# A change to a kernel

A Trainium2 kernel in raw Bass. Each change is traced through the code before it is run; then its result is given, and at the end why.

## The inputs

From the reference program:

~~~python
D_MODEL = 1024
BATCH = 1
SEQ = 256
DEPTH = 2
DEC_BATCH = 8
DEC_SEQ = 8
PAST_LEN = 2048
PAGE_SIZE = 128
N_MIXERS = 2
N_RWKV = (DEPTH + 1) // 2
N_CONV = DEPTH // 2
N_META = 16
HEAD_DIM = 64
N_HEADS = D_MODEL // HEAD_DIM
D_DECAY_LORA = 64
D_AAA_LORA = 64
D_GATE_LORA = 160
D_FF = 2816
CONV_W = 3
RMS_EPS = 1e-6
GN_EPS = 64e-5
kernel_name = "rwkv7_shortconv_macaron_hybrid_step"
_drawn_inputs = setup_inputs
def setup_inputs(seed: int = 0) -> dict:
    key = jax.random.key(seed)
    ks = iter(jax.random.split(key, 48))
    f32 = jnp.float32
    def nrm(shape, s):
        return jax.random.normal(next(ks), shape, f32) * s
    def unif(shape, lo, hi):
        return jax.random.uniform(next(ks), shape, f32, lo, hi)
    D, H, N, F = D_MODEL, N_HEADS, HEAD_DIM, D_FF
    return {
        'x_prompt': nrm((BATCH, SEQ, D), 1.0),
        'x_sample': nrm((DEC_BATCH, DEC_SEQ, D), 1.0),
        'state_wkv': nrm((N_RWKV, DEC_BATCH, H, N, N), 0.1),
        'state_shift': nrm((N_RWKV, DEC_BATCH, D), 1.0),
        'state_conv': nrm((N_CONV, DEC_BATCH, CONV_W - 1, D), 0.5),
        'meta': nrm((N_META, D), 1.0),
        'ffn_norm': 1.0 + nrm((DEPTH, 2, D), 0.01),
        'ffn_w_gu': nrm((DEPTH, 2, D, 2 * F), D ** -0.5),
        'ffn_w_down': nrm((DEPTH, 2, F, D), F ** -0.5),
        'mix_norm': 1.0 + nrm((DEPTH, D), 0.01),
        'final_norm': 1.0 + nrm((D,), 0.01),
        'rk_mu': unif((N_RWKV, 6, D), 0.0, 1.0),
        'rk_w_rkv': nrm((N_RWKV, 3, D, D), D ** -0.5),
        'rk_w0': unif((N_RWKV, D), -6.5, -1.5),
        'rk_w1': nrm((N_RWKV, D, D_DECAY_LORA), D ** -0.5),
        'rk_w2': nrm((N_RWKV, D_DECAY_LORA, D), 0.1 * D_DECAY_LORA ** -0.5),
        'rk_a0': nrm((N_RWKV, D), 0.1),
        'rk_a1': nrm((N_RWKV, D, D_AAA_LORA), D ** -0.5),
        'rk_a2': nrm((N_RWKV, D_AAA_LORA, D), 0.5 * D_AAA_LORA ** -0.5),
        'rk_g1': nrm((N_RWKV, D, D_GATE_LORA), D ** -0.5),
        'rk_g2': nrm((N_RWKV, D_GATE_LORA, D), D_GATE_LORA ** -0.5),
        'rk_k_k': 0.85 + nrm((N_RWKV, D), 0.05),
        'rk_k_a': 1.0 + nrm((N_RWKV, D), 0.05),
        'rk_r_k': -0.04 + nrm((N_RWKV, H, N), 0.05),
        'rk_ln_w': 1.0 + nrm((N_RWKV, D), 0.01),
        'rk_ln_b': nrm((N_RWKV, D), 0.01),
        'rk_w_o': nrm((N_RWKV, D, D), D ** -0.5),
        'sc_w_in': nrm((N_CONV, D, 3 * D), D ** -0.5),
        'sc_conv_w': nrm((N_CONV, CONV_W, D), CONV_W ** -0.5),
        'sc_w_out': nrm((N_CONV, D, D), D ** -0.5),
    }
def setup_inputs(seed=0):
    import zlib
    import numpy as np
    out = dict(_drawn_inputs(seed))
    spreads = {}
    factors = {'ffn_norm': 5.433,
     'mix_norm': 2.946,
     'final_norm': 5.824,
     'rk_w1': 8.0,
     'rk_w2': 8.0,
     'rk_ln_w': 8.0,
     'rk_ln_b': 8.0}
    for name, (base, spread) in spreads.items():
        noise = np.random.default_rng([zlib.crc32(name.encode()), seed]).standard_normal(out[name].shape)
        drawn = base * np.exp(spread * noise) if base else spread * noise
        out[name] = __import__('jax').numpy.asarray(drawn.astype(out[name].dtype))
    for name, factor in factors.items():
        out[name] = (out[name] * factor).astype(out[name].dtype)
    return out
~~~

## The kernel

This version passes the check below. Parts that the changes do not touch are left out, as marked.

~~~python
from contextlib import ExitStack
import concourse.bass as bass
from concourse import mybir
ALU = mybir.AluOpType
ACT = mybir.ActivationFunctionType
AX_X = mybir.AxisListType.X
F32 = mybir.dt.float32
F32R = mybir.dt.float32r
P = 128
D = 1024
KT = D // P
FF = 2816
FT = FF // P
META, SEQ, SEQS, STEPS = 16, 256, 8, 8
TP = META + SEQ
T = TP + SEQS * STEPS
HEADS, HD = 16, 64
PAIRS = HEADS // 2
C = 32
PAD = C - TP % C
TS = PAD + T
CHUNKS = TS // C
PCHUNKS = (PAD + TP) // C
SCH = CHUNKS - PCHUNKS
SPC = C // STEPS
# ... lines 26 to 33 left out
V_W0, V_A0, V_KK, V_KA, V_RK, V_LNW, V_LNB = range(13, 20)
V_CONV = 20
V_OMKA = 23
NVEC = 24
K_ONES = 0
K_BLOCK = 128
K_EYE = 256
# ... lines 41 to 44 left out
K_SEQROW = K_SEQCOL + SPC * C
K_SELT = K_SEQROW + SPC
NCONST = K_SELT + P * PAIRS
def build_program(nc, x_dram, vec_dram, const_dram, shift_dram, conv_dram, wkv_dram, gu_dram, down_dram,
                  mix_dram, wo_dram, scin_dram, scout_dram, blockeye_dram, y_out, wkvp_out, wkvs_out, shift_out,
                  convo_out, zt_dram, tt_dram):
    with ExitStack() as ctx:
        def sem(name):
            return ctx.enter_context(nc.semaphore(name))
        PS = ctx.enter_context(nc.psum_tensor("psum", [P, 8, 512], F32))
        top = [0]
        def at(name, shape, dt=F32, start=None):
            size = 4
            for n in shape[1:]:
                size *= n
            start = -(-top[0] // 32) * 32 if start is None else start
            t = nc.alloc_sbuf_tensor_at(name, shape, dt, offset=base + start)
            if start + size > top[0]:
                top[0] = start + size
            return t
# ... lines 65 to 70 left out
        vec = at("vec", [P, KT, NVEC])
        con = at("con", [P, NCONST])
        spare = at("spare", [P, 8])
        cin = at("cin", [P, KT * 2 * SEQS])
        shin = at("shin", [P, KT * SEQS])
        stage = at("stage", [P, KT, 2 + 2 * SEQS])
        shst = at("shst", [P, KT, 1 + SEQS])
        e_start = -(-top[0] // 32) * 32
        tmp = [at(f"tmp{i}", [P, TS]) for i in range(8)]
# ... lines 80 to 88 left out
        hlo = at("h_lo", [P, FT, T], F32R)
        vy = at("vy", [P, PAIRS, TS], start=a_start)
        xx = at("xx", [P, KT, T], start=a_start)
        m1 = a_start + 4 * PAIRS * TS
# ... lines 93 to 99 stand in the diff
        bk = at("bk", [P, PAIRS, CHUNKS, 2, C], start=o2)
        ohi = at("o_hi", [P, KT, T], F32R, start=o2)
        olo = at("o_lo", [P, KT, T], F32R, start=o2 + 4 * KT * T)
        o3 = o2 + 8 * PAIRS * TS
        z = at("z", [P, 2, PAIRS, CHUNKS, C], start=o3)
        sw = at("sw", [P, PAIRS, TS], start=o3)
        mixed_a = at("mixed_a", [P, KT, T], start=o3 + 4 * PAIRS * TS)
        fac = at("fac", [P, PAIRS, TS], start=o3 + 4 * PAIRS * TS)
        o4 = o3 + 8 * PAIRS * TS
# ... lines 109 to 114 stand in the diff
        thi = at("t_hi", [P, 2, T], F32R, start=acc_start)
        tlo = at("t_lo", [P, 2, T], F32R, start=iv + 4 * C * C + 2048)
        q = x_start
        uv = [at(f"uv{i}", [P, PAIRS, HD], start=q + (0, 2048, 16384)[i]) for i in range(3)]
# ... lines 119 to 128 left out
        us = at("us", [P, KT, SEQS, 2 + STEPS], start=o3 + 4 * KT * (2 + SEQ))
        cv = at("cv", [P, KT, SEQ + SEQS * STEPS], start=a_start)
# ... lines 131 to 186 left out
        def split_dve(dve, half, par, tiles):
            n = tiles * P
            dve.wait_ge(hi_ready, 2 * half + par + 1)
            dve.tensor_tensor(wlo[par][:, :n], raw[par][:, :n], whi[par][:, :n].bitcast(F32),
                              ALU.subtract).then_inc(lo_ready, 1)
# ... lines 192 to 205 left out
        def res_dve(dve, q, m, par, alpha, ps, ready, split=True):
            if q:
                c = RCOL[q]
                dve.wait_ge(slot_used, ready)
                dve.scalar_tensor_tensor(out=x[:, m, c:], in0=ps[:, :T - c], scalar=alpha, in1=x[:, m, c:],
                                         op0=ALU.mult, op1=ALU.add).then_inc(x_new, 1)
            if q in SPLITS:
                ver, g, c = SPLITS[q]
                dve.wait_ge(x_new, 8 * q + m + 1 if q else 8)
                dve.tensor_scalar(tmp[4 + par][:, :T - c], x[:, m, c:], vec[:, m, g:g + 1], None,
                                  ALU.mult).then_inc(xg_ready, 1)
        def res_dve_after(dve, q, m, par, first):
# ... lines 218 to 221 left out
            else:
                dve.wait_ge(acc_done, 8 * q + m)
                dve.tensor_tensor(acc[:, :T - c], acc[:, :T - c], tmp[6 + par][:, :T - c],
                                  ALU.add).then_inc(acc_done, 1)
            if q in SPLITS:
                ver, g, c = SPLITS[q]
                dve.wait_ge(xhi_ready, 8 * ver + m + 1)
                dve.tensor_tensor(xlo[:, m, :T - c], tmp[4 + par][:, :T - c],
                                  xhi[:, m, :T - c].bitcast(F32), ALU.subtract).then_inc(xlo_ready, 1)
        def res_act(act, q, m, par, m_is_two_on=True):
# ... lines 232 to 235 left out
            act.activation(tmp[6 + par][:, :T - c], x[:, m, c:], ACT.Square).then_inc(sq_ready, 1)
# ... lines 237 to 240 left out
        def norm_pe(pe, q, norm, n):
            pe.wait_ge(acc_done, 8 * q + 8)
            pe.matmul(PS[:, 6, :n], con[:, K_ONES:K_ONES + P], acc[:, :n], start=True, stop=True).then_inc(ss_done, 1)
# ... lines 244 to 329 left out
        def ffn_dve(dve, f):
# ... lines 331 to 333 left out
            def gu_slot(i, par, tiles, first=False):
# ... lines 335 to 339 left out
                dve.tensor_tensor(tmp[0][:, :n], PS[:, 2 * par, :n], rstd[:, :n], ALU.mult).then_inc(gate_scaled, 1)
                dve.tensor_tensor(tmp[2][:, :n], PS[:, 2 * par + 1, :n], rstd[:, :n], ALU.mult).then_inc(scaled, 1)
# ... lines 342 to 345 left out
                dve.tensor_tensor(tmp[3][:, :n], tmp[1][:, :n], tmp[2][:, :n], ALU.mult).then_inc(h_ready, 1)
                dve.wait_ge(hhi_ready, FT * f + s + 1)
                dve.tensor_tensor(hlo[:, bass.ds(s, 1), :n], tmp[3][:, :n], hhi[:, bass.ds(s, 1), :n].bitcast(F32),
                                  ALU.subtract).then_inc(hlo_ready, 1)
# ... lines 350 to 373 left out
        o_ready = sem("o_ready")
        ohi_ready = sem("ohi_ready")
        olo_ready = sem("olo_ready")
# ... lines 377 to 379 left out
        def link(dve, ins):
            line[0] += 1
            ins.then_inc(dve_line, 1)
            dve.wait_ge(dve_line, line[0])
# ... lines 384 to 393 left out
        def project_pe(pe, name, q, n, olo_base):
            first = stream[name][0]
            for s in range(4):
                pe_slot_wait(pe, first + s)
                pe.wait_ge(x_new, 8 * q + 2 * s - 2)
                if s == 0:
                    pe.wait_ge(scaled, SCALED_BEFORE[name])
                    if name == "wo":
                        pe.wait_ge(mix_evac, MIX_GROUPS - 4)
                banks = ((2 * s) % 4, (2 * s + 1) % 4)
                for k in range(KT):
                    if s == 0:
                        pe.wait_ge(olo_ready, olo_base + k + 1)
# ... lines 407 to 433 left out
        def conv_act(act):
            d = CONV
            first, ub = stream["scin"][0], used_base("scin")
            for s in range(12):
# ... lines 438 to 440 left out
                if s >= 8:
                    for m in (2 * (s - 8), 2 * (s - 8) + 1):
                        act.wait_ge(o_ready, KT + m + 1)
                        act.activation(ohi[:, m, :TN], tmp[2 + m % 2][:, :TN], ACT.Copy).then_inc(ohi_ready, 1)
            project_act(act, "scout", 5)
        TN = SEQ + SEQS * STEPS
        def conv_dve(dve):
# ... lines 448 to 450 left out
            for s in range(12):
# ... lines 452 to 456 left out
                if s < 8:
                    f = s
                    link(dve, dve.tensor_tensor(tmp[0][:, :n], PS[:, 2 * (s % 2), :n], rstd[:, :n], ALU.mult))
                    dve.tensor_tensor(tmp[2][:, :n], PS[:, 2 * (s % 2) + 1, :n], rstd[:, :n], ALU.mult).then_inc(scaled, 1)
# ... lines 461 to 474 left out
                else:
                    ms_ = (2 * (s - 8), 2 * (s - 8) + 1)
                    link(dve, dve.tensor_tensor(tmp[0][:, :TN], PS[:, 2 * (s % 2), 2:n], rstd[:, 2:n], ALU.mult))
                    dve.tensor_tensor(tmp[1][:, :TN], PS[:, 2 * (s % 2) + 1, 2:n], rstd[:, 2:n], ALU.mult).then_inc(scaled, 1)
                    dve.wait_ge(scaled, d["scaled"] + s + 3)
                    for m in ms_:
                        dve.tensor_tensor(tmp[2 + m % 2][:, :TN], tmp[m % 2][:, :TN], cv[:, m, :],
                                          ALU.mult).then_inc(o_ready, 1)
                    split_dve(dve, first // 2 + (s + 2) // 2, s % 2, BIG)
                    for m in ms_:
                        dve.wait_ge(ohi_ready, KT + m + 1)
                        dve.tensor_tensor(olo[:, m, :TN], tmp[2 + m % 2][:, :TN], ohi[:, m, :TN].bitcast(F32),
                                          ALU.subtract).then_inc(olo_ready, 1)
# ... lines 488 to 494 left out
        def final_dve(dve):
            norm_dve(dve, 6, TN)
            for k in range(KT):
                dve.scalar_tensor_tensor(out=cv[:, k, :], in0=x[:, k, 16:], scalar=vec[:, k, V_FINAL:V_FINAL + 1],
                                         in1=rstd[:, :TN], op0=ALU.mult, op1=ALU.mult).then_inc(y_ready, 1)
        y_ready = sem("y_ready")
        MIX_GROUPS = 27
# ... lines 502 to 518 left out
        YC = PAD + 14
        NY = TS - YC
# ... lines 521 to 525 left out
        mix_evac = sem("mix_evac")
# ... lines 527 to 550 left out
        rk_kept = sem("rk_kept")
# ... lines 552 to 558 left out
        inv_stored = [sem(f"inv_stored{i}") for i in range(2)]
        tt_loaded = [sem(f"tt_loaded{i}") for i in range(2)]
        shift_ready = sem("shift_ready")
        def mix_sp(sp):
# ... lines 563 to 579 left out
            sp.wait_ge(z_stored, 16 * HEADS)
            sp.dma_start(gt[1][0:HEADS, :], zt_dram[0].rearrange("h s t -> h (s t)")).then_inc(g_loaded, 16)
            sp.dma_start(gt[1][HEADS:SMALLS, :], zt_dram[9:].rearrange("c h s t -> (c h) (s t)")).then_inc(g_loaded, 16)
# ... lines 583 to 586 left out
            def load_inverses(i):
                c = ORDER[i]
                sp.wait_ge(inv_stored[0], 16) if 1 <= c < 9 else sp.wait_ge(inv_stored[1], 32)
                if i >= 2:
                    sp.wait_ge(u_done, 2 * (i - 1))
                for hh in range(2):
                    sp.dma_start(ttc[i % 2][HD * hh:HD * hh + C, :, :],
                                 tt_dram[c].rearrange("(p two) s t -> two s p t", two=2)[hh]).then_inc(tt_loaded[i % 2], 16)
# ... lines 595 to 597 left out
            def store_state(k):
                sp.wait_ge(seq_ready, k + 1)
                sp.dma_start(wkvs_out[k], s0s[k // SPC][:, k % SPC].rearrange("p a b -> p (a b)")).then_inc(seq_stored, 16)
            sp.wait_ge(inv_small, 2 * (BLK - 2) + 1)
            sp.dma_start(tt_dram[0].rearrange("h s t -> h (s t)"), gt[1][0:HEADS, :]).then_inc(inv_stored[1], 16)
            sp.dma_start(tt_dram[9:].rearrange("c h s t -> (c h) (s t)"), gt[1][HEADS:SMALLS, :]).then_inc(inv_stored[1], 16)
# ... lines 604 to 611 left out
            sp.dma_start(tt_dram[1:9].rearrange("c h s t -> (c h) (s t)"), gt[0][:, :]).then_inc(inv_stored[0], 16)
# ... lines 613 to 615 left out
            for i in range(2, CHUNKS):
# ... lines 617 to 619 left out
            store_state(SEQS - 1)
            sp.wait_ge(st_ready, 2 * PCHUNKS + 1)
            sp.dma_start(wkvp_out, st[PCHUNKS % 2][:].rearrange("p a b -> p (a b)")).then_inc(final_stored, 16)
            sp.wait_ge(seq_stored, 16 * SEQS)
            load_slot(sp, "wo", 2)
        SMALLS = (1 + SCH) * HEADS
# ... lines 626 to 628 left out
        seq_ready = sem("seq_ready")
# ... lines 630 to 639 left out
        y_evac = sem("y_evac")
        turn_done = sem("turn_done")
        vy_padded = sem("vy_padded")
        v_turned = sem("v_turned")
        kv_turned = sem("kv_turned")
        bk_turned = sem("bk_turned")
        sa_done = sem("sa_done")
        xt_ready = sem("xt_ready")
# ... lines 648 to 654 stand in the diff
            norm_pe(pe, 1, 1, T)
            group = [0]
            def open_group():
                g = group[0]
                group[0] += 1
                if 2 <= g < R_GROUP + 2:
                    pe.wait_ge(mix_evac, g - 1)
# ... lines 662 to 665 left out
                elif g == V_GROUP:
                    pe.wait_ge(rk_kept, 1)
                elif V_GROUP < g < GATE_GROUP:
                    pe.wait_ge(mix_evac, g - 5)
                elif g == GATE_GROUP:
                    pe.wait_ge(z_ready, 14)
                elif g > GATE_GROUP:
                    pe.wait_ge(mix_evac, g - 6)
# ... lines 674 to 733 left out
            def sum_rk(p):
# ... lines 735 to 737 left out
                pe.matmul(PS[0:HEADS, 0, :T], con[:, K_SEL + 16 * p:K_SEL + 16 * p + 16], tmp[p % 2][:, RD],
                          start=(p == 0), stop=(p == PAIRS - 1)).then_inc(rk_sum, 1)
            def turn_bk(p):
                if p:
                    pe.wait_ge(kv_turned, p)
                for c in range(CHUNKS):
                    for hh in range(2):
                        rows = slice(HD * hh, HD * hh + HD)
                        last = pe.matmul(PS[rows, 2 + c // 8, (c % 8) * HD:(c % 8 + 1) * HD],
                                         bk[rows, p, c, :, :].rearrange("p h t -> p (h t)"),
                                         con[rows, K_EYE:K_EYE + HD], start=True, stop=True)
                last.then_inc(bk_turned, 1)
            for p in range(PAIRS):
# ... lines 751 to 755 left out
                for c in range(CHUNKS):
                    for hh in range(2):
                        rows = slice(HD * hh, HD * hh + HD)
                        last = pe.matmul(PS[rows, Z_BANKS[p % 2] + c // 8, (c % 8) * 64:(c % 8) * 64 + 64],
                                         bk[rows, p, c, :, :].rearrange("p h t -> p (h t)"),
                                         ar[rows, :, p, c * C:c * C + C], start=True, stop=True)
# ... lines 762 to 769 left out
            project(10, XG, True, True)
            for s in range(4):
                project(11 + s, XV, s == 0)
            pe_slot_wait(pe, MIXB + 15)
# ... lines 774 to 788 stand in the diff
                    pe.wait_ge(gn_used, p - 1)
# ... lines 790 to 795 stand in the diff
        yc_ready = sem("yc_ready")
        yc_sq = sem("yc_sq")
        var_done = sem("var_done")
        gn_root = sem("gn_root")
# ... lines 800 to 802 left out
        def chain_pe(pe, gate_group):
            def x_out(p, hh):
                return PS[HD * hh:HD * hh + C, p // 4, (p % 4) * HD:(p % 4 + 1) * HD]
            def uv_of(i):
                c = ORDER[i]
                return uv[c % 3] if c < PCHUNKS else uvs[c - PCHUNKS]
            def turn_v(i):
                c = ORDER[i]
                if i:
                    pe.wait_ge(v_turned, i)
                else:
                    pe.wait_ge(vy_padded, 1)
                    pe.wait_ge(mix_evac, 19)
                    pe.wait_ge(z_ready, 16)
                for p in range(PAIRS):
                    for hh in range(2):
                        rows = slice(HD * hh, HD * hh + HD)
                        eye = con[rows, K_EYE:K_EYE + HD]
                        if c:
                            last = pe.matmul(PS[rows, 6, p * HD:p * HD + HD], vy[rows, p, (c - 1) * C:(c + 1) * C], eye,
                                             start=True, stop=True)
                        else:
                            last = pe.matmul(PS[HD * hh + C:HD * hh + 2 * C, 6, p * HD:p * HD + HD], vy[rows, p, 0:C], eye,
                                             start=True, stop=True)
                last.then_inc(turn_done, 1)
            def couple_v(i, p, hh):
                rows = slice(HD * hh + C, HD * hh + 2 * C)
                pe.matmul(x_out(p, hh), z[rows, 0, p, ORDER[i], :], uv_of(i)[rows, p, :],
                          start=(p % 4 == 0), stop=False, skip_group_check=True)
            def step_x(i, g):
# ... lines 833 to 835 left out
                else:
                    pe.wait_ge(xt_ready, c - PCHUNKS + 1)
# ... lines 838 to 846 left out
            def step_u(i, g):
                pe.wait_ge(tt_loaded[i % 2], 32 * (i // 2 + 1))
                pe.wait_ge(xs_ready, 2 * i + g + 1)
                if i == 0:
                    pe.wait_ge(mix_evac, 22)
# ... lines 852 to 855 left out
                if i + 1 < CHUNKS:
                    pe.wait_ge(v_turned, i + 2)
# ... lines 858 to 878 left out
            def state_rows(s):
                pe.wait_ge(s0_loaded[s], 16 * SPC)
                if s == 0:
                    pe.wait_ge(mix_evac, 23)
                for p in range(PAIRS):
                    for q in range(SPC):
                        lo = (PCHUNKS + s) * C + q * STEPS
                        for hh in range(2):
                            rows = slice(HD * hh, HD * hh + HD)
                            out = PS[rows, 4 + s, p * HD:p * HD + HD].rearrange("p (h t) -> p h t", h=2)
                            last = pe.matmul(out[:, :, q * STEPS:q * STEPS + STEPS], s0s[s][rows, q, p, :],
                                             ar[rows, :, p, lo:lo + STEPS], start=(p == 0 and q == 0), stop=False,
                                             skip_group_check=True)
                last.then_inc(sa_done, 1)
            def read_out(i):
# ... lines 894 to 896 left out
                if c < PCHUNKS and i >= 1:
                    pe.wait_ge(y_evac, i)
                for p in range(PAIRS):
                    for hh in range(2):
                        rows = slice(HD * hh, HD * hh + HD)
                        if c < PCHUNKS:
                            out = PS[rows, 7, p * C:p * C + C]
                            pe.matmul(out, st[c % 2][rows, p, :], ar[rows, 1, p, c * C:c * C + C],
                                      start=True, stop=False, skip_group_check=True)
                        else:
                            out = PS[rows, 4 + c - PCHUNKS, p * HD + C:p * HD + HD]
                        last = pe.matmul(out, uv_of(i)[rows, p, :], z[rows, 1, p, c, :],
                                         start=False, stop=True, skip_group_check=True)
                last.then_inc(y_done, 1)
# ... lines 911 to 919 stand in the diff
                        last = pe.matmul(PS[rows, Q_BANK[k], p * HD:p * HD + HD], kvm[k % 2][rows, p, :],
# ... lines 921 to 931 stand in the diff
            gate_group(2)
            gate_group(4)
            turn_v(1)
            gate_group(6)
            pe.wait_ge(v_turned, 1)
            pe.wait_ge(mix_evac, 21)
            for p in range(PAIRS):
                for hh in range(2):
                    couple_v(0, p, hh)
            for s in range(SCH):
                state_rows(s)
            for i in range(CHUNKS):
                step_x(i, 0)
                step_x(i, 1)
                if i + 2 < CHUNKS:
                    turn_v(i + 2)
                step_u(i, 0)
# ... lines 949 to 961 stand in the diff
            def split(k):
                split_act(act, (MIXB + k) // 2, k % 2, BIG, mix_out, LAST_GROUP[k - 2] + 1)
            def x_hi_tile(ver, k):
# ... lines 965 to 974 left out
            def evac(g, outs):
# ... lines 976 to 982 left out
                last.then_inc(mix_evac, 1)
            def take_kk(g):
                act.wait_ge(mix_out, g + 1)
                for j in range(2):
                    act.activation(ar[:, 0, 2 * g + j, PAD:], PS[:, BANKS[g] + j, PAD:TS], ACT.Copy,
                                   scale=vec[:, 2 * g + j, V_KK:V_KK + 1]).then_inc(kk_ready, 1)
            def factors(s):
                act.wait_ge(mix_evac, 11 + s)
                act.wait_ge(xlo_ready, 8 * XA + KT)
                for m in (2 * s, 2 * s + 1):
                    act.activation(fac[:, m, :].rearrange("p (c t) -> p c t", t=C), bk[:, m, :, 0, :], ACT.Identity,
                                   scale=vec[:, m, V_KA:V_KA + 1], bias=vec[:, m, V_OMKA:V_OMKA + 1]).then_inc(fac_ready, 1)
            def square_kk(p):
# ... lines 996 to 998 left out
                act.activation(tmp[SQUARES[p]][:, RD], ar[:, 0, p, PAD:], ACT.Square).then_inc(kk_sq, 1)
# ... lines 1000 to 1029 left out
            act.activation(tmp[0][:, :T], PS[:, 0, :T], ACT.Tanh).then_inc(mix_evac, 1)
            act.wait_ge(mix_evac, 5)
# ... lines 1032 to 1035 left out
            act.activation(tmp[1][:, :T], PS[:, 2, :T], ACT.Copy).then_inc(mix_evac, 1)
            act.wait_ge(mix_evac, 6)
# ... lines 1038 to 1044 left out
            for s in range(4):
                evac(10 + s, [(bk[:, m, :, 0, :], ACT.Sigmoid, vec[:, m, V_A0:V_A0 + 1], True) for m in (2 * s, 2 * s + 1)])
                factors(s)
                if s == 1:
                    act.wait_ge(kk_max, 1)
                    act.activation(tmp[3][0:HEADS, :T], tmp[3][0:HEADS, :T], ACT.Sqrt).then_inc(kk_root, 1)
# ... lines 1051 to 1057 left out
            for lo, hi, first, step in ((0, PCHUNKS, C - 1, C), (PCHUNKS, PCHUNKS + SEQS, PCHUNKS * C + STEPS - 1, STEPS)):
# ... lines 1059 to 1064 left out
            for p in range(PAIRS):
# ... lines 1066 to 1070 left out
                act.activation(bk[:, p, 8:].rearrange("p c h t -> p (c h t)"), PS[:, 3, :(CHUNKS - 8) * HD], ACT.Copy)\
                    .then_inc(kv_turned, 1)
            act.wait_ge(rk_sum, PAIRS)
            act.activation(rks[:, :], PS[0:HEADS, 0, :T], ACT.Copy).then_inc(rk_kept, 1)
# ... lines 1075 to 1078 left out
            act.activation(tmp[1][:, :T], PS[:, BANKS[G_GROUP] + 1, :T], ACT.Sigmoid).then_inc(mix_evac, 1)
            act.wait_ge(mix_evac, 15)
            act.wait_ge(lora_in, 1)
            act.activation(thi[:, 0, :], tmp[0][:, :T], ACT.Copy).then_inc(lora_hi, 1)
            act.activation(thi[:, 1, :], tmp[1][:, :T], ACT.Copy).then_inc(lora_hi, 1)
            for s in range(4):
                split(13 + s)
# ... lines 1086 to 1096 stand in the diff
            for p in range(PAIRS):
                act.wait_ge(o_ready, p + 1)
                act.activation(ohi[:, p, :NY], tmp[2 + p % 4][:, :NY], ACT.Copy).then_inc(ohi_ready, 1)
            act.wait_ge(final_stored, 16)
            project_act(act, "wo", 2)
        def chain_act(act, take_gate, split):
            def take_v(i):
# ... lines 1104 to 1106 left out
                if c == 0:
                    for hh in range(2):
                        rows = slice(HD * hh + C, HD * hh + 2 * C)
                        last = act.activation(uv[0][rows, :, :], src[rows], ACT.Copy)
                    last.then_inc(v_turned, 1)
                else:
                    if 3 <= c < PCHUNKS:
                        act.wait_ge(y_done, POS[c - 3] + 1)
                    dst = uv[c % 3] if c < PCHUNKS else uvs[c - PCHUNKS]
                    act.activation(dst[:, :, :], src, ACT.Copy).then_inc(v_turned, 1)
            def mask(k):
                if k >= 2:
                    act.wait_ge(q_done, k - 1)
                act.activation(kvm[k % 2][:], bk[:, :, PCHUNKS + k // SPC].rearrange("p a h t -> p a (h t)"), ACT.Copy,
                               scale=con[:, K_SEQROW + k % SPC:K_SEQROW + k % SPC + 1]).then_inc(kvm_ready, 1)
# ... lines 1122 to 1132 left out
            for i in range(CHUNKS):
# ... lines 1134 to 1141 left out
                for g in range(2):
                    act.wait_ge(u_done, 2 * i + g + 1)
                    dst = uv[c % 3] if c < PCHUNKS else uvs[c - PCHUNKS]
# ... lines 1145 to 1147 left out
                if i + 2 < CHUNKS:
                    take_v(i + 2)
                if 1 <= i <= SEQS:
                    mask(i - 1)
        def mix_pool(pool):
            seqs = slice(TP, T, STEPS)
            for k in range(KT):
                pool.wait_ge(hc_ready, k + 1)
                pool.tensor_tensor(xx[:, k, 1:], hc[:, k, :T - 1], hc[:, k, 1:], ALU.subtract).then_inc(xx_all, 1)
                pool.tensor_scalar(xx[:, k, 0:1], hc[:, k, 0:1], -1.0, None, ALU.mult)
# ... lines 1158 to 1167 stand in the diff
            dve.tensor_copy(bass.AP(gt[1], 0, [[C * C, SMALLS], [C + 1, C]]), one[0:SMALLS, 0:1].to_broadcast([SMALLS, C]))\
                .then_inc(inv_small, 1)
            dve.tensor_copy(bass.AP(gt[0], 0, [[C * C, P], [C + 1, C]]), one[:, 0:1].to_broadcast([P, C])).then_inc(inv_large, 1)
            def blocks(first, rows, cols):
                return bass.AP(gt[1], first, [[C * C, SMALLS], [BLK * (C + 1), 2], rows, cols])
            for i in range(C - 2):
# ... lines 1174 to 1179 left out
                if small:
# ... lines 1181 to 1184 left out
                    dve.tensor_tensor(os, blocks(rs, [C, rs], [0, ns]), blocks(rs * C + rs + 1, [0, rs], [1, ns]),
                                      ALU.mult).then_inc(inv_small, 1)
                dve.wait_ge(inv_large, 2 * i + 1)
                dve.tensor_tensor(o, g[:, 0:r, r:r + 1].to_broadcast([P, r, n]),
                                  g[:, r:r + 1, r + 1:].to_broadcast([P, r, n]), ALU.mult).then_inc(inv_large, 1)
                if small:
                    dve.wait_ge(inv_small, 2 * i + 2)
                    dve.tensor_tensor(blocks(rs + 1, [C, rs], [1, ns]), blocks(rs + 1, [C, rs], [1, ns]), os,
                                      ALU.add).then_inc(inv_small, 1)
                dve.wait_ge(inv_large, 2 * i + 2)
                dve.tensor_tensor(g[:, 0:r, r + 1:], g[:, 0:r, r + 1:], o, ALU.add).then_inc(inv_large, 1)
        def mix_dve(dve):
# ... lines 1197 to 1199 left out
            def mixed(ver, k):
                if ver not in AHEAD:
                    dve.wait_ge(xlo_ready, 8 * ver + (max(k - 3, 0) if ver in (XG, XV) else k - 1))
                dve.scalar_tensor_tensor(out=mixture(ver, k), in0=xx[:, k, :],
                                         scalar=vec[:, k, V_MU + MU[ver]:V_MU + MU[ver] + 1], in1=hc[:, k, :],
                                         op0=ALU.mult, op1=ALU.add).then_inc(xg_ready, 1)
            def low(ver, k):
                dve.wait_ge(xhi_ready, 8 * ver + k + 1)
                dve.tensor_tensor(xlo[:, k, :], mixture(ver, k), xhi[:, k, :].bitcast(F32),
                                  ALU.subtract).then_inc(xlo_ready, 1)
            def normed(k):
                dve.scalar_tensor_tensor(out=hc[:, k, :], in0=x[:, k, :], scalar=vec[:, k, V_MIX:V_MIX + 1],
                                         in1=rstd[:], op0=ALU.mult, op1=ALU.mult).then_inc(hc_ready, 1)
            def lora_low(n, k):
                dve.wait_ge(lora_hi, n + 1)
                dve.tensor_tensor(tlo[:, k, :], tmp[n % 2][:, :T], thi[:, k, :].bitcast(F32), ALU.subtract).then_inc(lora_lo, 1)
            def r_decayed(p):
# ... lines 1217 to 1219 left out
                dve.tensor_tensor(ar[:, 1, p, PAD:], PS[:, BANKS[g] + p % 2, :T], tmp[p % 2][:, RD],
                                  ALU.mult).then_inc(r_scaled, 1)
# ... lines 1222 to 1251 left out
            dve.wait_ge(mix_evac, 4)
# ... lines 1253 to 1262 left out
            dve.tensor_scalar(tmp[3][0:HEADS, :T], PS[0:HEADS, 6, :T], 1e-24, None, ALU.max).then_inc(kk_max, 1)
            split(6)
            dve.wait_ge(kk_root, 1)
            dve.reciprocal(rstd[0:HEADS, :], tmp[3][0:HEADS, :T]).then_inc(kk_inv, 1)
            split(7)
            dve.wait_ge(mix_evac, 14)
# ... lines 1269 to 1285 left out
            for p in range(PAIRS):
# ... lines 1287 to 1291 left out
                dve.scalar_tensor_tensor(out=tmp[p % 2][:].rearrange("p (c t) -> p c t", t=C),
                                         in0=ar[:, 1, p, :].rearrange("p (c t) -> p c t", t=C),
                                         scalar=vec[:, p, V_RK:V_RK + 1], in1=bk[:, p, :, 1, :],
                                         op0=ALU.mult, op1=ALU.mult).then_inc(rk_ready, 1)
# ... lines 1296 to 1301 left out
                for i, (c0, c1) in enumerate(((0, 8), (8, CHUNKS))):
                    n = (c1 - c0) * 2 * C
                    dve.tensor_tensor(z[:, :, p, c0:c1, :].rearrange("p h c t -> p c h t"),
                                      PS[:, Z_BANKS[p % 2] + i, :n].rearrange("p (c h t) -> p c h t", h=2, t=C),
                                      con[:, K_ZMASK + c0 * 2 * C:K_ZMASK + c1 * 2 * C]
                                      .rearrange("p (c h t) -> p c h t", h=2, t=C), ALU.mult).then_inc(z_ready, 1)
# ... lines 1308 to 1313 left out
            split(12)
            lora_low(2, 0)
            lora_low(3, 1)
# ... lines 1317 to 1344 stand in the diff
            factor = fac[:, p, :].rearrange("p (c t) -> p c t", t=C)
            b, k = bk[:, p, :, 0, :], bk[:, p, :, 1, :]
            link(dve, dve.tensor_tensor_scan(sw[:, p, PAD:], con[:, K_SCAN + PAD:K_SCAN + TS], sw[:, p, PAD:], 0.0,
                                             ALU.mult, ALU.add))
            dve.wait_ge(kk_spread, p + 1)
            dve.tensor_tensor(ar[:, 0, p, PAD:], PS[:, 4 + p % 2, :T], ar[:, 0, p, PAD:], ALU.mult).then_inc(a_normed, 1)
            dve.wait_ge(fac_ready, p + 1)
            dve.tensor_tensor(k, k, factor, ALU.mult).then_inc(logs_ready, 1)
            dve.wait_ge(a_normed, p + 1)
            dve.scalar_tensor_tensor(out=b, in0=a, scalar=-1.0, in1=b, op0=ALU.mult, op1=ALU.mult).then_inc(b_ready, 1)
        def pair_back(dve, p):
            dve.wait_ge(decays, 2 * p + 1)
            dve.wait_ge(b_ready, p + 1)
            for a0, n, size in ((PAD, 1, C - PAD), (C, PCHUNKS - 1, C), (PCHUNKS * C, SEQS, STEPS)):
                e = tmp[2 + p % 2][:, a0:a0 + n * size].rearrange("p (n s) -> p n s", s=size)
                a = ar[:, 0, p, a0:a0 + n * size].rearrange("p (n s) -> p n s", s=size)
                last = dve.tensor_tensor(a[:, :, 1:], a[:, :, 1:], e[:, :, :size - 1], ALU.mult)
# ... lines 1362 to 1364 left out
            dve.tensor_tensor(bk[:, p], bk[:, p], e.to_broadcast([P, CHUNKS, 2, C]), ALU.mult).then_inc(bk_scaled, 1)
        bk_padded = sem("bk_padded")
        b_ready = sem("b_ready")
# ... lines 1368 to 1374 stand in the diff
                if c < PCHUNKS:
                    src = PS[:, 7, 0:PAIRS * C].rearrange("p (a t) -> p a t", t=C)
                else:
                    src = PS[:, 4 + c - PCHUNKS, :].rearrange("p (a h t) -> p a h t", h=2, t=C)[:, :, 1, :]
                dve.tensor_copy(ar[:, 1, :, c * C:c * C + C], src).then_inc(y_evac, 1)
            def new_state(k):
                state = s0s[k // SPC][:, k % SPC]
                dve.wait_ge(q_done, k + 1)
                link(dve, dve.tensor_tensor(state, state, PS[:, Q_BANK[k], :].rearrange("p (a b) -> p a b", b=HD), ALU.add))
                dve.tensor_tensor(state, state, dend[:, :, PCHUNKS + k:PCHUNKS + k + 1].to_broadcast([P, PAIRS, HD]),
                                  ALU.mult).then_inc(seq_ready, 1)
            dve.wait_ge(mix_out, MIX_GROUPS)
            dve.memset(st[0][:], 0.0).then_inc(st_ready, 1)
            split(17)
            for i in range(CHUNKS):
# ... lines 1390 to 1392 left out
                for g in range(2):
                    dve.wait_ge(u_done, 2 * i + g + 1)
                    dst = uv[c % 3] if c < PCHUNKS else uvs[c - PCHUNKS]
                    dve.tensor_copy(dst[0:C, 4 * g:4 * g + 4, :],
                                    PS[0:C, 2 + g, 0:256].rearrange("p (a b) -> p a b", b=HD)).then_inc(uv_dve, 1)
                if c < PCHUNKS:
                    for g in range(2):
                        dve.wait_ge(s_done, 2 * c + g + 1)
                        if c >= 1:
                            dve.wait_ge(y_done, POS[c - 1] + 1)
                        ps = slice(4 * g, 4 * g + 4)
                        link(dve, dve.tensor_tensor(sd[:, ps, :], st[c % 2][:, ps, :],
                                                    PS[:, 2 + g, 256:].rearrange("p (a b) -> p a b", b=HD), ALU.add))
                        dve.tensor_tensor(st[(c + 1) % 2][:, ps, :], sd[:, ps, :],
# ... lines 1407 to 1415 stand in the diff
            sp.dma_start(x[:], x_dram).then_inc(loaded, 16)
            sp.dma_start(vec[:], vec_dram).then_inc(loaded, 16)
            load_slot(sp, "gu0", 0)
            load_slot(sp, "gu0", 1)
            sp.dma_start(con[:], const_dram).then_inc(con_loaded, 16)
# ... lines 1421 to 1537 left out
        "vec": tiles(vectors),
# ... lines 1539 to 1565 left out
~~~

## The check

Each version is built for the chip and then run in the instruction-level simulator with its race detector on. The run must end, and the outputs must be finite and agree with the reference within bounds. A version can fail by a data race, a semaphore race, a deadlock, NaN or inf, wrong values, a read of memory that it has not written, or a refusal by the build. The simulator fills memory that was never written with NaN and refuses most reads of bytes that still belong to an earlier tile.

## Change 1, to the kernel above

~~~diff
--- before.py
+++ after.py
@@ -93,7 +93,8 @@
         hc = at("hc", [P, KT, T], start=m1)
         gate = at("gate", [P, KT, T], start=m1)
         iv = m1 + 4 * KT * T
-        o1 = iv + 4 * C * C + 2048 + 8 * T
+        o1 = iv + 4 * PAIRS * (T - 14)
+        hb = at("hb", [P, PAIRS, T - 14], start=iv)
         ar = at("ar", [P, 2, PAIRS, TS], start=o1)
         mixed_w = at("mixed_w", [P, KT, T], start=o1 + 4 * PAIRS * TS)
         o2 = o1 + 8 * PAIRS * TS
@@ -109,6 +110,7 @@
         dend = at("dend", [P, PAIRS, PCHUNKS + SEQS], start=o4)
         rks = at("rks", [HEADS, T], start=o4 + 4 * PAIRS * (PCHUNKS + SEQS))
         one = at("one", [P, C], start=o4 + 4 * PAIRS * (PCHUNKS + SEQS) + 4 * T)
+        centre = at("centre", [P, P], start=o4 + 4 * PAIRS * (PCHUNKS + SEQS) + 4 * T + 4 * C)
         gt = [at("gt0", [P, C * C], start=iv), at("gt1", [P, C * C], start=e_start + 6 * 4 * TS)]
         outer = [at(f"outer{i}", [P, C * C // 4], start=iv + 4 * C * C + 1024 * i) for i in range(2)]
         assert e_start + 24 * TS + 4 * C * C <= acc_start
@@ -648,7 +650,7 @@
         ORDER = [9, 10, 0, 1, 2, 3, 4, 5, 6, 7, 8]
         POS = {c: i for i, c in enumerate(ORDER)}
         PROMPTS_BEFORE = [sum(c < PCHUNKS for c in ORDER[:i]) for i in range(CHUNKS + 1)]
-        Q_BANK = [4, 4, 5, 4, 5, 4, 5, 4]
+        Q_BANK = [4, 5, 4, 5, 4, 5, 4, 5]
         kvm_ready = sem("kvm_ready")
         q_done = sem("q_done")
         def mix_pe(pe):
@@ -774,15 +776,19 @@
             pe.wait_ge(lora_lo, 4)
             chain_pe(pe, lambda m: lora_out(15, 0, (0, 1), tiles=(m, m + 2)))
             pe.wait_ge(y_evac, CHUNKS)
-            for p in range(PAIRS):
-                if p >= 2:
-                    pe.wait_ge(yc_ready, p - 1)
-                pe.matmul(PS[:, p % 2, :NY], con[:, K_BLOCK:K_BLOCK + P], ar[:, 1, p, YC:], start=True, stop=True)\
-                    .then_inc(mean_done, 1)
+            pe.wait_ge(centre_ready, 1)
+            def centred(p):
+                if p >= 4:
+                    pe.wait_ge(yc_ready, p - 3)
+                pe.matmul(PS[:, p % 4, :NY], centre[:, :], ar[:, 1, p, YC:], start=True, stop=True).then_inc(mean_done, 1)
+            for p in range(3):
+                centred(p)
             for p in range(PAIRS):
                 pe.wait_ge(yc_sq, p + 1)
                 pe.matmul(PS[0:HEADS, 6, :NY], con[:, K_SEL + 16 * p:K_SEL + 16 * p + 16],
                           tmp[6 + p % 2][:, :NY], start=(p == 0), stop=(p == PAIRS - 1)).then_inc(var_done, 1)
+                if p + 3 < PAIRS:
+                    centred(p + 3)
             pe.wait_ge(gn_inv, 1)
             for p in range(PAIRS):
                 if p >= 2:
@@ -790,6 +796,7 @@
                 pe.matmul(PS[:, 4 + p % 2, :NY], con[0:HEADS, K_SELT + P * p:K_SELT + P * p + P], rstd[0:HEADS, :NY],
                           start=True, stop=True).then_inc(gn_spread, 1)
             project_pe(pe, "wo", 2, T - 14, 0)
+        centre_ready = sem("centre_ready")
         mean_done = sem("mean_done")
         rk_spread = sem("rk_spread")
         bonus_ready = sem("bonus_ready")
@@ -911,9 +918,9 @@
             def step_q(k):
                 s = k // SPC
                 pe.wait_ge(kvm_ready, k + 1)
-                pe.wait_ge(y_evac, POS[PCHUNKS + (0 if k < 2 else 1)] + 1)
+                pe.wait_ge(y_evac, POS[PCHUNKS + 1] + 1)
                 if k:
-                    pe.wait_ge(seq_ready, k if Q_BANK[k] == Q_BANK[k - 1] else max(k - 1, 0))
+                    pe.wait_ge(bonus_ready, k)
                 for p in range(PAIRS):
                     for hh in range(2):
                         rows = slice(HD * hh, HD * hh + HD)
@@ -921,11 +928,10 @@
                                          uvs[s][rows, p, :], start=True, stop=True)
                 last.then_inc(q_done, 1)
             def spread_rk(b):
-                pe.wait_ge(v_turned, CHUNKS)
-                pe.wait_ge(seq_ready, SEQS - 1)
-                if b >= 2:
-                    pe.wait_ge(bonus_ready, b - 1)
-                pe.matmul(PS[:, (6, 5)[b % 2], :NY], con[0:HEADS, K_SELT + P * b:K_SELT + P * b + P], rks[:, 14:],
+                pe.wait_ge(rk_kept, 1)
+                if b:
+                    pe.wait_ge(seq_ready, b)
+                pe.matmul(PS[:, 9 - Q_BANK[b], :NY], con[0:HEADS, K_SELT + P * b:K_SELT + P * b + P], rks[:, 14:],
                           start=True, stop=True).then_inc(rk_spread, 1)
             gate_group(0)
             turn_v(0)
@@ -949,13 +955,11 @@
                 step_u(i, 1)
                 if 2 <= i < SEQS + 2:
                     step_q(i - 2)
+                    spread_rk(i - 2)
                 if ORDER[i] < PCHUNKS:
                     step_s(i, 0)
                     step_s(i, 1)
                 read_out(i)
-                if i >= CHUNKS - 2:
-                    for b in range(4 * (i - CHUNKS + 2), 4 * (i - CHUNKS + 2) + 4):
-                        spread_rk(b)
         def mix_act(act):
             dn = used_base("down0")
             norm_act(act, 1, T)
@@ -1086,11 +1090,12 @@
                 evac(V_GROUP + s, [(vy[:, m, PAD:], ACT.Copy, None, False) for m in (2 * s, 2 * s + 1)])
             chain_act(act, lambda s: evac(GATE_GROUP + s, [(gate[:, m, :], ACT.Copy, None, False) for m in (2 * s, 2 * s + 1)]),
                       split)
+            act.activation(spare[:, 1:2], con[:, K_ONES:K_ONES + 1], ACT.Sqrt)
             for p in range(PAIRS):
-                act.wait_ge(yc_ready, p + 1)
+                act.wait_ge(mean_done, p + 1)
                 if p >= 2:
                     act.wait_ge(var_done, p - 1)
-                act.activation(tmp[6 + p % 2][:, :NY], ar[:, 1, p, YC:], ACT.Square).then_inc(yc_sq, 1)
+                act.activation(tmp[6 + p % 2][:, :NY], PS[:, p % 4, :NY], ACT.Square).then_inc(yc_sq, 1)
             act.wait_ge(var_done, PAIRS)
             act.activation(ms[0:HEADS, :NY], PS[0:HEADS, 6, :NY], ACT.Sqrt, bias=GN_EPS, scale=1.0 / HD)\
                 .then_inc(gn_root, 1)
@@ -1158,10 +1163,6 @@
                 pool.wait_ge(xx_all, k + 1)
                 pool.tensor_tensor(xx[:, k, seqs], shin[:, SEQS * k:SEQS * k + SEQS], hc[:, k, seqs],
                                    ALU.subtract).then_inc(xx_ready, 1)
-            for p in range(PAIRS):
-                pool.wait_ge(ohi_ready, p + 1)
-                pool.tensor_tensor(olo[:, p, :NY], tmp[2 + p % 4][:, :NY], ohi[:, p, :NY].bitcast(F32),
-                                   ALU.subtract).then_inc(olo_ready, 1)
         def inverses(dve, split):
             g = gt[0][:, :].rearrange("p (s t) -> p s t", t=C)
             dve.wait_ge(g_loaded, 64)
@@ -1317,28 +1318,35 @@
             dve.wait_ge(xg_ready, 8 * XV + KT)
             dve.memset(vy[:, :, 0:PAD], 0.0).then_inc(vy_padded, 1)
             inverses(dve, split)
+            link(dve, dve.tensor_scalar(centre[:, :], con[:, K_BLOCK:K_BLOCK + P], -1.0 / HD, None, ALU.mult))
+            for hh in range(2):
+                rows = slice(HD * hh, HD * hh + HD)
+                last = dve.tensor_tensor(centre[rows, rows], centre[rows, rows], con[rows, K_EYE:K_EYE + HD], ALU.add)
+            last.then_inc(centre_ready, 1)
             split(16)
             chain_dve(dve, split)
             for p in range(PAIRS):
                 dve.wait_ge(mean_done, p + 1)
-                dve.scalar_tensor_tensor(out=ar[:, 1, p, YC:], in0=PS[:, p % 2, :NY], scalar=-1.0 / HD, in1=ar[:, 1, p, YC:],
-                                         op0=ALU.mult, op1=ALU.add).then_inc(yc_ready, 1)
+                dve.wait_ge(yc_sq, p + 1)
+                dve.tensor_tensor(ar[:, 1, p, YC:], PS[:, p % 4, :NY], gate[:, p, 14:], ALU.mult).then_inc(yc_ready, 1)
             dve.wait_ge(gn_root, 1)
             dve.reciprocal(rstd[0:HEADS, :NY], ms[0:HEADS, :NY]).then_inc(gn_inv, 1)
             dve.wait_ge(seq_stored, 16 * SEQS)
+            def low_o(p):
+                dve.wait_ge(ohi_ready, p + 1)
+                dve.tensor_tensor(olo[:, p, :NY], tmp[2 + p % 4][:, :NY], ohi[:, p, :NY].bitcast(F32),
+                                  ALU.subtract).then_inc(olo_ready, 1)
             for p in range(PAIRS):
                 t = tmp[2 + p % 4][:, :NY]
-                if p >= 4:
-                    dve.wait_ge(olo_ready, p - 3)
                 dve.wait_ge(gn_spread, p + 1)
                 dve.wait_ge(yc_ready, PAIRS)
                 dve.wait_ge(bonus_ready, PAIRS)
                 dve.tensor_tensor(t, PS[:, 4 + p % 2, :NY], ar[:, 1, p, YC:], ALU.mult).then_inc(gn_used, 1)
+                if p:
+                    low_o(p - 1)
                 dve.wait_ge(gn_used, p + 1)
-                link(dve, dve.scalar_tensor_tensor(out=t, in0=t, scalar=vec[:, p, V_LNW:V_LNW + 1], in1=vy[:, p, YC:],
-                                                   op0=ALU.mult, op1=ALU.add))
-                dve.scalar_tensor_tensor(out=t, in0=t, scalar=vec[:, p, V_LNB:V_LNB + 1], in1=gate[:, p, 14:],
-                                         op0=ALU.add, op1=ALU.mult).then_inc(o_ready, 1)
+                dve.tensor_tensor(t, t, hb[:, p, :], ALU.add).then_inc(o_ready, 1)
+            low_o(PAIRS - 1)
             project_dve(dve, "wo", 2)
         def pair_front(dve, p):
             a = ar[:, 0, p, :].rearrange("p (c t) -> p c t", t=C)
@@ -1368,7 +1376,13 @@
         def chain_dve(dve, split):
             def bonus(b):
                 dve.wait_ge(rk_spread, b + 1)
-                dve.tensor_tensor(vy[:, b, YC:], PS[:, (6, 5)[b % 2], :NY], vy[:, b, YC:], ALU.mult).then_inc(bonus_ready, 1)
+                dve.wait_ge(mix_evac, MIX_GROUPS)
+                dve.wait_ge(inv_stored[0], 16)
+                dve.tensor_tensor(hb[:, b, :], PS[:, 9 - Q_BANK[b], :NY], vy[:, b, YC:], ALU.mult).then_inc(bonus_ready, 1)
+                dve.wait_ge(bonus_ready, b + 1)
+                link(dve, dve.scalar_tensor_tensor(out=hb[:, b, :], in0=hb[:, b, :], scalar=vec[:, b, V_LNB:V_LNB + 1],
+                                                   in1=gate[:, b, 14:], op0=ALU.add, op1=ALU.mult))
+                link(dve, dve.tensor_scalar(gate[:, b, 14:], gate[:, b, 14:], vec[:, b, V_LNW:V_LNW + 1], None, ALU.mult))
             def take_y(i):
                 c = ORDER[i]
                 dve.wait_ge(y_done, i + 1)
@@ -1407,9 +1421,7 @@
                                           dend[:, ps, c:c + 1].to_broadcast([P, 4, HD]), ALU.mult).then_inc(st_ready, 1)
                 if 2 <= i < SEQS + 2:
                     new_state(i - 2)
-                if i >= CHUNKS - 2:
-                    for b in range(4 * (i - CHUNKS + 2), 4 * (i - CHUNKS + 2) + 4):
-                        bonus(b)
+                    bonus(i - 2)
             take_y(CHUNKS - 1)
         @block.sync
         def _(sp):
~~~

### Trace

1. The hunks, in order.
   - Layout: `o1` moves from `iv + 4*C*C + 2048 + 8*T` to `iv + 4*PAIRS*(T - 14)`. A new `hb` [P, 8, 322] starts at `iv`.
   - A new `centre` [P, 128] follows `one`.
   - `Q_BANK` becomes a strict 4, 5 alternation.
   - PE tail: `centred(p)` uses banks p % 4 and waits on `centre_ready` and `yc_ready`; it runs three ahead of the `var_done` matmuls.
   - `step_q`: waits on `y_evac` 2 and `bonus_ready` k. `spread_rk(b)`: bank `9 - Q_BANK[b]`, waits on `rk_kept` and `seq_ready` b; it now follows each `step_q`.
   - ACT: a dummy Sqrt into `spare`, then squares read from PSUM.
   - Pool: its `olo` loop is removed.
   - DVE: builds `centre`, forms `yc` times `gate`, takes over the low halves as `low_o`, and runs the last stage as an add of `hb`.
   - `bonus(b)`: new waits `mix_evac, MIX_GROUPS` and `inv_stored[0], 16`, with writes to `hb` and `gate`. It now runs at trips 2 to 9.

2. Layout numbers. TP = 272, T = 336, PAD = 16, TS = 352, CHUNKS = 11, PCHUNKS = 9. `hb` takes 4*8*322 = 10304 bytes, against the old 4096 + 2048 + 2688 = 8832. Growth is 1472 bytes plus 512 for `centre`, and 10304 is a multiple of 32. `hb` covers `gt[0]`, both `outer` tiles and `tlo`, and ends exactly at the new `o1`. The space total cannot be formed from the printed lines.

3. Is old data under `hb` still in use at its first write? `gt[0]` is last read by the one store `sp.dma_start(tt_dram[1:9]...).then_inc(inv_stored[0], 16)`, and `bonus` waits for 16. `tlo` is read by the gate LoRA matmuls, and their end is implied by `dve.wait_ge(mix_out, MIX_GROUPS)` at the head of the chain. The reuse is guarded.

4. `centre`. The scaled block matrix is written under `link`, then two adds of the identity run on rows 0–63 and 64–127. Both SBUF inputs of each add start on the same quadrant. Only the last add carries `centre_ready`; both run on the in-order DVE queue, and PE reads `centre` after `y_evac, CHUNKS`, far later on that queue. Its values give I − ones/64 per head, the same centring as the removed `scalar_tensor_tensor`.

5. `step_q` and `spread_rk` at the first trip, i = 2, k = 0. The wait `y_evac, POS[10] + 1` is 2, met by `take_y` of chunks 9 and 10. Where `take_y(1)` is issued is in left-out lines 1390–1392, and the old code already waited on that value at k = 2. The Q product goes to bank 4 and the spread to bank 5, so no bank is shared. At k = 1 PE waits `bonus_ready, 1` before overwriting bank 5, and `spread_rk(1)` waits `seq_ready, 1` before bank 4. Each bank's reader is waited on, provided `bonus(0)` runs.

6. Can `bonus(0)` run? Its second wait is `dve.wait_ge(mix_evac, MIX_GROUPS)`, with `MIX_GROUPS = 27`. The neighbouring `dve.wait_ge(mix_out, MIX_GROUPS)` uses the same number on a different semaphore: `mix_out` counts finished groups, `mix_evac` counts ACT evacuations. Does every group yield a `mix_evac`?

7. Counting `mix_evac`. After the Tanh, ACT waits for 5, and after the next copy for 6. `evac(10 + s)` is followed in `factors` by `act.wait_ge(mix_evac, 11 + s)`, so group 13 brings 14, and DVE waits for 14 too. The R groups are read straight from PSUM by DVE: `dve.tensor_tensor(ar[:, 1, p, PAD:], PS[:, BANKS[g] + p % 2, :T], ...).then_inc(r_scaled, 1)`. That is 8 tiles in 4 groups, without `mix_evac`. The G sigmoid then raises the count to 15, matching `act.wait_ge(mix_evac, 15)`. Four V evacuations give 19, which `turn_v(0)` requires before reading `vy`. Four gate evacuations give 23.

8. Does the bank recycling agree? Early groups wait `mix_evac, g - 1`, meaning group g − 2 is evacuated. V groups after the first wait `g - 5` for the same lag of two: an offset of four, exactly the R groups. With G at 18, V is 19–22 and GATE 23–26, making 27 groups. Group 24 waits for g − 6 = 18, which is group 21 evacuated. All of this fits.

9. Independent uses of the final value: `state_rows(0)` waits `mix_evac, 23`, `couple_v` 21, `step_u` 22, and the wo projection waits `pe.wait_ge(mix_evac, MIX_GROUPS - 4)`, also 23. The `- 4` is the correction for the groups without an evacuation increment. Could left-out lines add four more? The ACT loops after the gate evacuations count `v_turned`, `kvm_ready` and the like in every printed line; lines 1122–1132 and 1134–1147 are unseen, but four further `mix_evac` increments there would have no printed group to belong to. The final count is therefore 23, and no hunk adds an increment.

10. The consequence at i = 2. DVE finishes `new_state(0)`, enters `bonus(0)`, passes `rk_spread` 1, and blocks at `mix_evac >= 27` with the count at 23. `bonus_ready` stays 0. PE at trip 3 stops at `pe.wait_ge(bonus_ready, 1)` in `step_q(1)`, or earlier on a DVE increment. SP stops on `seq_ready` 2 in a later `store_state`, and ACT on `x_done`. Nobody left can raise `mix_evac`.

11. The remaining places, briefly.
   - In the tail, PE keeps up to four centred banks, and bank p % 4 is reused only after `yc_ready, p - 3`.
   - DVE reads that bank after `yc_sq, p + 1`, so ACT and DVE do not collide on it.
   - PE needs `yc_sq, p + 1` before `var_done`, and ACT needs `var_done, p - 1`: acyclic.
   - With `low_o(p - 1)` on DVE, tile `tmp[2 + p % 4]` is read by the low half of p − 4 earlier on the same engine, which replaces the removed `olo_ready` wait; `gn_used` and later waits separate them.
   - DVE reading one PSUM input with `gate` or `vy` is legal. ACT squaring from PSUM is legal.
   - None of this is reached.

12. Weighing. The reuse of `iv`, the alternated banks and the new tail hold in the printed lines. The certain fault is the added wait on `mix_evac` for 27 where only 23 increments come; it applies on every schedule, before any output of the chain is finished. The forecast is a hang in the first `bonus`. What remains uncertain is the unseen increments and the unseen SBUF limit.

Verdict before the run: it deadlocks (chance of passing: 5 in 100).

### Result

The version deadlocked.

~~~text
DeadlockException: Deadlock detected!
simulate(): machine quiescent with 40 timeline(s) still parked — deadlock:
  The program has branches, so an instruction said to be still to come may never run.
  Core 0: DVE is stuck at I-3196 (EventSemaphore, just before kernel.py:1381): mix_evac (Sem130) is 23 and must be >= 27. Everything found on this core that adds to it has run; ACT I-1279 (Activation, ker
~~~

## Trying a fix

Step 9 of the trace found this fault. The message stops DVE on `mix_evac` at 23, needing 27: the added `dve.wait_ge(mix_evac, MIX_GROUPS)` counts four R groups that raise `r_scaled` instead. The repair must wait for the last gate evacuation, `MIX_GROUPS - 4`, as the wo projection does.

~~~diff
--- before.py
+++ after.py
@@ -1377,5 +1377,5 @@
             def bonus(b):
                 dve.wait_ge(rk_spread, b + 1)
-                dve.wait_ge(mix_evac, MIX_GROUPS)
+                dve.wait_ge(mix_evac, MIX_GROUPS - 4)
                 dve.wait_ge(inv_stored[0], 16)
                 dve.tensor_tensor(hb[:, b, :], PS[:, 9 - Q_BANK[b], :NY], vy[:, b, YC:], ALU.mult).then_inc(bonus_ready, 1)
~~~

The count reached 23 in the failed run, so `bonus(0)` passes, and 23 still covers the last write of `gate`. `bonus_ready` then frees PE for `step_q(1)`. The build already accepted the space. Untested so far are the new tail, the order of waits on banks 4 and 5, and overlaps of `hb` and `centre` with tiles in left-out lines. The printed waits close each one checked, so a pass is likely. Chance of passing: 86 in 100.

The patched version passed the check.

The run confirms that every wait in the patched version is met and that the outputs agree with the reference; it was not run on a chip. The patch cures the fault: 23 is the last gate evacuation, so `gate` is complete before `bonus` reads it. It gives up no part of the change. The new tail and the alternated banks passed with it, but no run tested either alone.

## Why change 1 failed

The rule comes from the code and the message: a wait above the total of all increments never ends. Before the change nothing in `bonus` waited on this counter: it read `vy` and not `gate`, so it needed no gate evacuation. A chip would hang too (not run); the Trainium skill's page on debugging hangs lists an unsatisfiable semaphore wait as a cause.

The trace in hindsight. The forecast was right, and by the real cause. Steps 6 to 9 decided it, and they hold; the patched version bears them out by ending with the lower count.

Recounted, 4 * 8 * 322 = 10304 and 4096 + 2048 + 2688 = 8832 hold. The line range "1134–1147" in step 9 is too wide, since 1142 to 1144 are printed.

Step 9 dismissed increments in the left-out ACT lines by inference; the message settled that. Step 5 left the place of `take_y` unseen; DVE got past the wait for `rk_spread` in `bonus`, so it did not block there. The SBUF limit is settled too: the failing version was built, and the patched one has the same layout.

To carry over. When a change adds a wait for the final value of a counter, add up every increment of that very semaphore: here a constant that counts groups fits `mix_out`, while `mix_evac` skips the four groups that another engine evacuates.
